# A change to a kernel

A Trainium2 kernel in raw Bass. Each change is traced through the code before it is run; then its result is given, and at the end why.

## The inputs

From the reference program:

~~~python
D_MODEL = 1024
BATCH = 1
SEQ = 1024
DEPTH = 2
GRID_W = 64
CTX_LEN = 256
HEAD_DIM = 64
ROPE_THETA = 10000.0
ROPE_PAIRS_PER_AXIS = HEAD_DIM // 4
QBLOCK = 128
WINDOW = 128
A_HEADS = 8
A_KV_HEADS = 2
B_HEADS = 4
B_V_DIM = 2 * HEAD_DIM
C_HEADS = 8
C_KV_HEADS = 2
N_BRANCHES = 3
A_WIDTH = A_HEADS * HEAD_DIM
B_WIDTH = B_HEADS * B_V_DIM
C_WIDTH = C_HEADS * HEAD_DIM
Q_SIZES = (A_HEADS * HEAD_DIM, B_HEADS * 2 * HEAD_DIM, C_HEADS * HEAD_DIM, N_BRANCHES * D_MODEL)
KV_SIZES = (A_KV_HEADS * HEAD_DIM, A_KV_HEADS * HEAD_DIM, B_HEADS * 2 * HEAD_DIM, B_HEADS * B_V_DIM,
            C_KV_HEADS * HEAD_DIM, C_KV_HEADS * HEAD_DIM)
Q_COLS = sum(Q_SIZES)
IN_COLS = Q_COLS + sum(KV_SIZES)
N_GROUPS = 4
EXPERTS_PER_GROUP = 8
N_EXPERTS = N_GROUPS * EXPERTS_PER_GROUP
TOP_K = 2
EXPERT_HIDDEN = D_MODEL // 2
N_MOD = 6
EPS = 1e-6
NEG_INF = -1e30
kernel_name = "hybrid_diffusion_backbone_ctx_prefix"
~~~

The reference program's inputs, by name, type and shape:

~~~text
x: float32 [1, 1024, 1024]
c: float32 [1, 1024]
ctx: float32 [1, 256, 1024]
c_ctx: float32 [1024]
w_ada: float32 [2, 1024, 6144]
b_ada: float32 [2, 6144]
w_in: float32 [2, 1024, 6144]
a_qnorm: float32 [2, 64]
a_knorm: float32 [2, 64]
b_qnorm: float32 [2, 64]
b_knorm: float32 [2, 64]
c_qnorm: float32 [2, 64]
c_knorm: float32 [2, 64]
lambda_q1: float32 [2, 64]
lambda_k1: float32 [2, 64]
lambda_q2: float32 [2, 64]
lambda_k2: float32 [2, 64]
b_subln: float32 [2, 128]
c_sink: float32 [2, 8]
w_branch_a: float32 [2, 512, 1024]
w_branch_b: float32 [2, 512, 1024]
w_branch_c: float32 [2, 512, 1024]
w_out: float32 [2, 1024, 1024]
w_router_group: float32 [2, 1024, 4]
w_router_expert: float32 [2, 1024, 32]
w_exp_gate: float32 [2, 32, 1024, 512]
w_exp_up: float32 [2, 32, 1024, 512]
w_exp_down: float32 [2, 32, 512, 1024]
~~~

## The kernel

This version passes the check below. Parts that the changes do not touch are left out, as marked.

~~~python
from collections import namedtuple
from contextlib import ExitStack
import math
import numpy as np
import concourse.bass as bass
from concourse import mybir
P = 128
F32 = mybir.dt.float32
F32R = mybir.dt.float32r
BF16 = mybir.dt.bfloat16
I32 = mybir.dt.int32
U32 = mybir.dt.uint32
# ... lines 13 to 16 left out
DEPTH, D, SEQ, CTX = 2, 1024, 1024, 256
# ... lines 18 to 31 left out
NG, EG, NE, EH = 4, 8, 32, 512
# ... lines 33 to 35 left out
    def __init__(self, sem, slots=0, unit=1):
        self.sem, self.slots, self.unit = sem, slots, unit
    def done(self, g):
        return (g + (1 + self.slots)) * self.unit
# ... lines 40 to 43 left out
def later(g, lag):
    return not isinstance(g, int) or g >= lag
# ... lines 46 to 77 left out
def stage_modulation(nc, io, scr):
    GROUPS, STRIPS, RING = DEPTH * N_MOD * D // 2048, 4, 12
    with Stage(nc, "modulation") as st:
# ... lines 81 to 85 left out
        acc = [st.ps(f"mod_acc{b}", [P, 512]) for b in range(2)]
# ... lines 87 to 95 left out
        with nc.Block() as block:
# ... lines 97 to 124 left out
            def _(pe):
                pe.wait_ge(silu.sem, silu.done(0))
                for g in range(GROUPS):
                    if later(g, 2):
                        pe.wait_ge(add.sem, add.done((g - 2) * STRIPS + STRIPS - 1))
                    for k in range(KD):
                        i = g * KD + k
                        pe.wait_ge(w_in[i % RING].sem, w_in[i % RING].done(i // RING))
                        for j in range(STRIPS):
                            m = pe.matmul(acc[g % 2][32 * j:32 * j + 2, :], sT[:, k, :],
# ... lines 135 to 137 left out
            def _(dve):
                dve.wait_ge(b_in.sem, b_in.done(GROUPS * STRIPS - 1))
                for g in range(GROUPS):
# ... lines 141 to 143 left out
                    for j in range(STRIPS):
                        q = slice(32 * j, 32 * j + 2)
                        dve.tensor_tensor(row[g % 2][q, :], acc[g % 2][q, :], bias[q, g, :], ALU.add
# ... lines 147 to 161 left out
def project_heads(nc, io, scr, l, nq, st, inner, ident, hT):
# ... lines 163 to 189 left out
    acc = [st.ps(f"proj_acc{b}", [P, 512], inner) for b in range(4)]
# ... lines 191 to 223 left out
    def exists(p):
        return not isinstance(p, int) or 0 <= p <= 5
# ... lines 226 to 231 left out
    def table_of(kind, p, s, which, n):
        row = min(tile_of(p, s), NL)
        if isinstance(kind, int):
            tb = table[:, kind, row, which, :]
        else:
            tb = table[:, ds(kind, 1), row, which, :].rearrange("p o d -> p (o d)")
        return tb.unsqueeze(1).to_broadcast([P, n, HD])
    w_in = io["w_heads"][l].rearrange("(k p) n -> p k n", p=P)
    with nc.Block() as block:
        @block.sync
        def _(sp):
# ... lines 243 to 284 left out
            def body(p):
                for s in range(steps(p)):
# ... lines 287 to 297 left out
                    if s in (3, 6) and exists(p + 1):
                        load(p + 1, s // 6)
                    q, r = lagged(p, s - 3)
                    if exists(q):
# ... lines 302 to 310 left out
        def _(act):
            def split(p, hf):
# ... lines 313 to 315 left out
                act.copy(w_split[hf][:, 0, :, :], w_raw[hf][:, :, :]).then_inc(w_hi.sem, 1)
            def stage_heads(p, s):
# ... lines 318 to 321 left out
                act.copy(staged[b][:, :, :], turn[b][:, :].rearrange("p (h n) -> p h n", h=4)).then_inc(ev.sem, 1)
            def round_heads(p, s):
# ... lines 324 to 327 left out
                act.copy(halves[b][:, :, 0, :], turned[b][:, :].rearrange("p (h d) -> p h d", h=4)
# ... lines 329 to 336 left out
            def norm_hi(t):
                act.wait_ge(ntr.sem, ntr.done(t))
                act.copy(hT[:, 0, :, t * P:(t + 1) * P], acc_h[:, :].rearrange("p (k n) -> p k n", k=KD)
                         ).then_inc(nhi.sem, 1)
            def body(p):
                for s in range(steps(p)):
# ... lines 343 to 350 left out
                    if s == steps(p) // 2 + 2 and exists(p + 1):
                        split(p + 1, 0)
                    q, r = lagged(p, s - 2)
                    lag = exists(q) and not is_value(q, r)
                    if is_value(p, s):
# ... lines 356 to 363 left out
                        act.copy(v_staged[b][:, :], acc[s % 4][:, 0:HALF]).then_inc(v_ev.sem, 1)
# ... lines 365 to 368 left out
                    act.activation(square[b][:, :], acc[s % 4][:, 0:HALF], ACT.Square).then_inc(sq.sem, 1)
# ... lines 370 to 372 left out
                    if exists(q1):
# ... lines 374 to 382 left out
        def _(dve):
# ... lines 384 to 415 left out
            def body(p):
                for s in range(steps(p)):
# ... lines 418 to 425 left out
                    if s == steps(p) // 2 + 2 and exists(p + 1):
# ... lines 427 to 438 left out
                    if exists(q):
# ... lines 440 to 445 left out
                    dve.tensor_tensor(normed[b][:, :].rearrange("p (h d) -> p h d", h=4),
                                      acc[s % 4][:, 0:HALF].rearrange("p (h d) -> p h d", h=4),
# ... lines 448 to 464 left out
        def _(pool):
# ... lines 466 to 475 left out
            def body(p):
                for s in range(steps(p)):
# ... lines 478 to 494 left out
                    if exists(q):
# ... lines 496 to 507 left out
        def _(pe):
            def transposes(p, s):
                g, b = first(p) + s, s % 2
                pe.wait_ge(hl.sem, hl.done(g))
                pe.wait_ge(hh.sem, hh.done(g))
                if later(g, 2):
                    pe.wait_ge(ev.sem, ev.done(g - 2))
                for h in range(4):
                    m = pe.transpose(turn[b][:, h * P:(h + 1) * P],
                                     halves[b][:, h, :, :].rearrange("p c d -> p (c d)").bitcast(F32), ident[:, :])
                m.then_inc(tr.sem, 1)
# ... lines 519 to 525 left out
            def body(p):
                for s in range(steps(p)):
# ... lines 528 to 540 left out
                    for i, (a, c) in enumerate(((0, 0), (0, 1), (1, 0))):
                        for k in range(KD):
                            m = pe.matmul(acc[s % 4][:, 0:HALF], hT[:, a, k, t * P:(t + 1) * P],
# ... lines 544 to 547 left out
                    if exists(q) and not is_value(q, r):
# ... lines 549 to 570 left out
Attention = namedtuple("Attention", "sync_first sync sync_last tensor scalar vector gpsimd qk pv yd last y_out")
AttentionBuffers = namedtuple("AttentionBuffers", "const_in ident keys queries values probs probsT out stat scores acc "
                              "halves halves_out")
def attend_gqa(nc, io, scr, l, nq, st, shared, banded, first=None, before_it=None):
    q_slot, k_slot, v_col, y_col = (16, SLOT_CK, P, 2 * 512) if banded else (0, SLOT_AK, 0, 0)
    NS = 2 * nq
    tag = "c" if banded else "a"
    ident, keys, queries, values, probs, probsT, out, stat, scores, acc, halves, halves_out = (
        shared.ident, shared.keys, shared.queries, shared.values, shared.probs, shared.probsT, shared.out,
        shared.stat, shared.scores, shared.acc, shared.halves, shared.halves_out)
    k_in, q_in, v_in, y_out = ([st.dma(f"{tag}_{n}{b}") for b in range(2)] for n in (
        "keys_loaded", "queries_loaded", "values_loaded", "out_stored"))
    qk, mx, nb, ex, tr, ca, cv, pv, hc, tb, sm, rc, yd = (st.event(f"{tag}_{n}") for n in (
# ... lines 584 to 594 left out
    steps = [Step(s % nq, banded) for s in range(NS)]
# ... lines 596 to 599 left out
    def wait_copied(eng, i, s):
        if exists(i):
            eng.wait_ge(ca.sem, ca.done(i * NS + s))
            if by_dve(i, s) is not None:
                eng.wait_ge(cv.sem, cv.done(by_dve(i, s)))
    def before(i, s):
        return (i, s) if s >= 0 else (i - 1, s + NS)
    def exists(i):
        return not isinstance(i, int) or i >= 0
# ... lines 609 to 623 left out
    def loads(sp):
        def load(i, b):
            if isinstance(i, int) and i == 0 and first:
                sp.wait_ge(first.qk.sem, first.qk.done(4 * NS - 1))
                sp.wait_ge(first.pv.sem, first.pv.done(4 * NS - 1))
            if not isinstance(i, int) or i > 0:
                sp.wait_ge(qk.sem, qk.done((i - 1) * NS + (b + 1) * nq - 1))
            for half in range(2):
                for rep in range(2):
                    sp.dma_start(keys[b][rep * HD:(rep + 1) * HD, half, :].bitcast(F32),
                                 scr["qk"][ds(i // 2 + k_slot, 1), half * HD:(half + 1) * HD, :].rearrange(
                                     "o p n -> (o p) n")).then_inc(k_in[b].sem, 16)
            sp.dma_start(queries[b][:, :].bitcast(F32),
                         scr["qk"][ds(i * 2 + b + q_slot, 1), :, :].rearrange("o p n -> (o p) n")
                         ).then_inc(q_in[b].sem, 16)
            if not isinstance(i, int) or i > 0:
                sp.wait_ge(pv.sem, pv.done((i - 1) * NS + (b + 1) * nq - 1))
            sp.dma_start(values[b][:, :, :], scr["v"].rearrange("(t p) n -> p t n", p=P)[
                :, :, ds(v_col + (i // 2) * HD, HD)]).then_inc(v_in[b].sem, 16)
        def store(i, b):
            sp.wait_ge(yd.sem, yd.done(i * NS + (b + 1) * nq - 1))
            sp.dma_start(scr["y"][0:nq * P, :].rearrange("(t p) n -> p t n", p=P)[
                :, :, ds(y_col + (i * 2 + b) * HD, HD)], out[b][:, :, :]).then_inc(y_out[b].sem, 16)
        return load, store
    def sync_first(sp):
        load, _ = loads(sp)
        if banded:
            sp.dma_start(band[:, :, :], io["k_band"]).then_inc(band_in.sem, 16)
            sp.dma_start(sink[:, :], io["c_sink"][l].partition_broadcast(P)).then_inc(band_in.sem, 16)
        load(0, 0)
        load(0, 1)
    def sync(sp):
        load, store = loads(sp)
        def body(i):
            if exists(i - 1):
                store(i - 1, 1)
                load(i, 1)
            store(i, 0)
            if not isinstance(i, int) or i < 3:
                load(i + 1, 0)
        body(0)
        with sp.Fori(1, 3) as i:
            body(i)
        body(3)
        store(3, 1)
    def sync_last(sp):
        for b in range(2):
            sp.wait_ge(y_out[b].sem, y_out[b].done(3))
    def tensor(pe):
        def transposes(i, s):
            g, b, sx = i * NS + s, s % 2, steps[s]
            pe.wait_ge(ex.sem, ex.done(g))
            for j in range(sx.n):
                m = pe.transpose(scores[b][:, j * P:(j + 1) * P], probs[b][:, j * P:(j + 1) * P], ident[:, :])
            m.then_inc(tr.sem, 1)
        def sum_values(i, s):
            g, b, sx, hb = i * NS + s, s % 2, steps[s], s // nq
            wait_copied(pe, i, s)
            if later(g, 2):
                pe.wait_ge(yd.sem, yd.done(g - 2))
            if s % nq == 0:
                pe.wait_ge(v_in[hb].sem, v_in[hb].done(i))
            for j, kt in enumerate(sx.tiles):
                half = slice(j % 2 * HD, (j % 2 + 1) * HD)
                m = pe.matmul(acc[b][half, 0:P], values[hb][:, kt, :], probsT[b][:, j, :],
                              start=(j < 2), stop=(j >= sx.n - 2))
            m.then_inc(pv.sem, 1)
        def turn_back(i, s):
            g, b = i * NS + s, s % 2
            pe.wait_ge(hc.sem, hc.done(g))
            pe.matmul(acc[b][:, P:P + HD], halves_out[b][:, :], halves[:, :], start=True, stop=True
                      ).then_inc(tb.sem, 1)
        def body(i):
            for s in range(NS):
                g, b, hb, sx = i * NS + s, s % 2, s // nq, steps[s]
                if s % nq == 0:
                    pe.wait_ge(k_in[hb].sem, k_in[hb].done(i * 4 + 3))
                    pe.wait_ge(q_in[hb].sem, q_in[hb].done(i))
                wait_copied(pe, *before(i, s - 2))
                for col, a, n in sx.runs:
                    masked = sx.mask0 is not None and a < NL
                    for half in range(2):
                        m = pe.matmul(scores[b][:, col:col + n * P], queries[hb][:, sx.t * P:(sx.t + 1) * P],
                                      keys[hb][:, half, a * P:(a + n) * P], start=(half == 0),
                                      stop=(half == 1 and not masked))
                    if masked:
                        m = pe.matmul(scores[b][:, col:col + n * P], ident_r[:, :],
# ... lines 711 to 722 stand in the diff
        if banded:
            pe.wait_ge(const_split.sem, const_split.done(1))
            pe.wait_ge(before_it.yd.sem, before_it.yd.done(before_it.last))
        else:
            pe.wait_ge(const_in.sem, const_in.done(0))
            pe.wait_ge(halves_ready.sem, halves_ready.done(0))
        bodies(pe, body)
        turn_back(3, NS - 3)
        transposes(3, NS - 1)
        sum_values(3, NS - 2)
        sum_values(3, NS - 1)
        turn_back(3, NS - 2)
        turn_back(3, NS - 1)
    def scalar(act):
        def copy_out(i, s):
            g, b, n = i * NS + s, s % 2, steps[s].by_act
            act.wait_ge(tr.sem, tr.done(g))
            if later(g, 2):
# ... lines 741 to 752 stand in the diff
                act.activation(probs[b][:, 0:sx.n * P], scores[b][:, sx.cols], ACT.Exp, scale=SCORE_SCALE,
                               bias=stat[:, s % 4, 1:2], accum_out=stat[:, s % 4, 2:3]).then_inc(ex.sem, 1)
                if banded:
                    act.activation(stat[:, s % 4, 4:5], sink[:, ds(i * 2 + s // nq, 1)], ACT.Exp,
                                   bias=stat[:, s % 4, 1:2]).then_inc(es.sem, 1)
# ... lines 758 to 764 stand in the diff
            if n == n1:
                return
            dve.wait_ge(tr.sem, tr.done(g))
            if later(g, 2):
# ... lines 769 to 780 stand in the diff
                dve.wait_ge(es.sem, es.done(g))
                dve.tensor_tensor(stat[:, k, 5:6], stat[:, k, 2:3], stat[:, k, 4:5], ALU.add
                                  ).then_inc(sm.sem, 1)
                dve.wait_ge(sm.sem, sm.done(g))
            total = 5 if banded else 2
            dve.reciprocal(stat[:, k, 3:4], stat[:, k, total:total + 1]).then_inc(rc.sem, 1)
            dve.wait_ge(rc.sem, rc.done(g))
            dve.wait_ge(tb.sem, tb.done(g))
            if s % nq == 0 and exists(i - 1):
                dve.wait_ge(y_out[hb].sem, y_out[hb].done(i - 1))
            elif s % nq == 0 and first:
                dve.wait_ge(first.y_out[hb].sem, first.y_out[hb].done(3))
            dve.tensor_scalar(out[hb][:, s % nq, :], acc[b][:, P:P + HD], stat[:, k, 3:4], None, ALU.mult
                              ).then_inc(yd.sem, 1)
        def body(i):
            for s in range(NS):
                g, b, k, sx = i * NS + s, s % 2, s % 4, steps[s]
                dve.wait_ge(qk.sem, qk.done(g))
                dve.tensor_reduce(stat[:, k, 0:1], scores[b][:, sx.cols], AX.X, ALU.max).then_inc(mx.sem, 1)
                dve.wait_ge(mx.sem, mx.done(g))
                if banded:
                    dve.tensor_scalar(stat[:, k, 1:2], stat[:, k, 0:1], -SCORE_SCALE,
                                      neg_sink[:, ds(i * 2 + s // nq, 1)], ALU.mult, ALU.min
                                      ).then_inc(nb.sem, 1)
                else:
                    dve.tensor_scalar(stat[:, k, 1:2], stat[:, k, 0:1], -SCORE_SCALE, None, ALU.mult
                                      ).then_inc(nb.sem, 1)
                q, r = before(i, s - 1)
                if exists(q):
                    copy_out(q, r)
# ... lines 811 to 819 stand in the diff
            dve.tensor_copy(band_r[:, :, :], band[:, :, :]).then_inc(const_split.sem, 1)
            dve.tensor_scalar(neg_sink[:, :], sink[:, :], -1.0, None, ALU.mult).then_inc(const_split.sem, 1)
            dve.wait_ge(const_split.sem, const_split.done(2))
        else:
            dve.wait_ge(const_in.sem, const_in.done(0))
            dve.tensor_tensor(halves[:, :], ident[:, 0:HD], ident[:, HD:P], ALU.add).then_inc(halves_ready.sem, 1)
# ... lines 826 to 833 stand in the diff
def lambda_init(l):
    return 0.8 - 0.6 * math.exp(-0.3 * l)
def attend_b(nc, io, scr, l, nq, st, shared, before_it):
    NH, VD = 4, 2 * HD
    ident = shared.ident
    keys = st.sb("b_keys", [P, 2, 2, 2, T], F32R)
    values = st.sb("b_values", [P, 2, NT, VD])
    out = st.sb("b_out", [P, 2, nq, VD])
    queries = st.sb("b_queries", [P, 2, T], F32R)
    p0 = [st.sb(f"p0_{b}", [P, T]) for b in range(2)]
    p1 = [st.sb(f"p1_{b}", [P, T]) for b in range(2)]
    probsT = [st.sb(f"b_probsT{b}", [P, NT, P]) for b in range(2)]
    lam_in = st.sb("lambda_vectors", [P, 4, HD])
    lam_mul = st.sb("lambda_products", [P, 2, HD])
    lam = st.sb("lambda", [P, 8])
    stat = st.sb("b_stat", [P, 2, 12])
    scores, acc = shared.scores, shared.acc
    lam_ld = st.dma("lambdas_loaded")
    k_in, v_in, y_out = st.dma("b_keys_loaded"), st.dma("b_values_loaded"), st.dma("b_out_stored", 2)
    q_in = [st.dma(f"b_queries_loaded{b}") for b in range(2)]
    qk = [st.event(f"b_scores_done{c}") for c in range(2)]
    mx = [st.event(f"b_row_max{c}") for c in range(2)]
    nb = [st.event(f"b_bias_ready{c}") for c in range(2)]
    ex = [st.event(f"b_exp_done{c}") for c in range(2)]
    lm, cf, df, tr, ca, pv, rc, yd = (
        st.event("lambda_step"), st.event("coefficient_step"), st.event("b_difference"),
        st.event("b_probs_transposed"), st.event("b_copied_out"), st.event("b_values_summed"),
        st.event("b_reciprocal"), st.event("b_out_ready"))
    dd, p1_scaled = st.event("difference_by_dve"), st.event("p1_scaled")
    taken = st.event("pool_waits_taken")
    steps = [Step(t, False) for t in range(nq)]
    def before(n, s):
        return (n, s) if s >= 0 else (n - 1, s + nq)
    def exists(n):
        return not isinstance(n, int) or n >= 0
    def heads(eng, body):
        body(0)
        with eng.Fori(1, NH) as n:
            body(n)
    def loads(sp):
        def load_kv(n, par, prev):
            if prev is not None:
                sp.wait_ge(qk[1].sem, qk[1].done(prev * nq + nq - 1))
            for half in range(2):
                for rep in range(2):
                    for c in range(2):
                        sp.dma_start(keys[rep * HD:(rep + 1) * HD, ds(par, 1), c, half, :].rearrange(
                                         "p o n -> p (o n)").bitcast(F32),
                                     scr["qk"][ds(n * 2 + (SLOT_BK + c), 1), half * HD:(half + 1) * HD, :
                                               ].rearrange("o p n -> (o p) n")).then_inc(k_in.sem, 16)
            if prev is not None:
                sp.wait_ge(pv.sem, pv.done(prev * nq + nq - 1))
            sp.dma_start(values[:, ds(par, 1), :, :].rearrange("p o t n -> p (o t) n"),
                         scr["v"].rearrange("(t p) n -> p t n", p=P)[:, :, ds(n * VD + 2 * P, VD)]
                         ).then_inc(v_in.sem, 16)
        def load_q(n, half):
            a, b = (0, nq // 2 * P) if half == 0 else (nq // 2 * P, nq * P)
            if not isinstance(n, int) or n > 0:
                sp.wait_ge(qk[1].sem, qk[1].done((n - 1) * nq + b // P - 1))
            sp.dma_start(queries[:, :, a:b].bitcast(F32), scr["qk"][ds(n * 2 + 8, 2), :, a:b].rearrange(
                "c p n -> p c n")).then_inc(q_in[half].sem, 16)
        def store(n):
            sp.wait_ge(yd.sem, yd.done(n * nq + nq - 1))
            sp.dma_start(scr["y"][0:nq * P, :].rearrange("(t p) n -> p t n", p=P)[
                :, :, ds(512 + n * VD, VD)],
                out[:, ds(n % 2, 1), :, :].rearrange("p o t n -> p (o t) n")).then_inc(y_out.sem, 16)
        return load_kv, load_q, store
    def sync_first(sp):
        load_kv, load_q, _ = loads(sp)
        y_out.credit(sp)
        for j, name in enumerate(("lambda_q1", "lambda_q2", "lambda_k1", "lambda_k2")):
            sp.dma_start(lam_in[:, j, :], io[name][l].partition_broadcast(P)).then_inc(lam_ld.sem, 16)
        load_kv(0, 0, None)
        load_q(0, 0)
        load_q(0, 1)
        load_kv(1, 1, None)
    def sync(sp):
        load_kv, load_q, store = loads(sp)
        load_q(1, 0)
        load_q(1, 1)
# ... lines 914 to 922 left out
    def tensor(pe):
        def transposes(n, s):
            g, b, sx = n * nq + s, s % 2, steps[s]
            pe.wait_ge(df.sem, df.done(g))
            pe.wait_ge(dd.sem, dd.done(g))
            if not isinstance(g, int) or g < NH * nq - 1:
                pe.wait_ge(ex[0].sem, ex[0].done(g + 1))
            else:
                pe.wait_ge(ex[1].sem, ex[1].done(g - 1))
            for j in range(sx.n):
                m = pe.transpose(scores[1 - b][:, j * P:(j + 1) * P], p0[b][:, j * P:(j + 1) * P], ident[:, :])
            m.then_inc(tr.sem, 1)
        def sum_values(n, s):
# ... lines 936 to 941 left out
            for j, kt in enumerate(sx.tiles):
                v = values[:, ds(n % 2, 1), kt, :].rearrange("p o n -> p (o n)")
                m = pe.matmul(acc[b][:, 0:VD], probsT[b][:, j, :], v, start=(j == 0), stop=(j == sx.n - 1))
            m.then_inc(pv.sem, 1)
# ... lines 946 to 953 left out
        def body(n):
            for s in range(nq):
# ... lines 956 to 966 left out
                q, r = before(n, s - 2)
                if exists(q):
                    sum_values(q, r)
                q, r = before(n, s - 1)
                if exists(q):
# ... lines 972 to 977 left out
    def scalar(act):
        def copy_out(n, s):
            g, b, w = n * nq + s, s % 2, steps[s].n
            act.wait_ge(tr.sem, tr.done(g))
            if later(g, 2):
                act.wait_ge(pv.sem, pv.done(g - 2))
            act.copy(probsT[b][:, 0:w, :], scores[1 - b][:, 0:w * P].rearrange("p (j n) -> p j n", n=P)
# ... lines 985 to 991 left out
        def body(n):
            for s in range(nq):
# ... lines 994 to 1001 left out
                q, r = before(n, s - 1)
                if exists(q):
# ... lines 1004 to 1008 left out
    def vector(dve):
# ... lines 1010 to 1031 left out
        def finish(n, s):
            g, b = n * nq + s, s % 2
            dve.wait_ge(pv.sem, pv.done(g))
            if s == 0:
                dve.wait_ge(y_out.sem, y_out.free(n))
            dve.tensor_scalar(out[:, ds(n % 2, 1), s, :].rearrange("p o n -> p (o n)"), acc[b][:, 0:VD],
                              stat[:, b, 8:9], None, ALU.mult).then_inc(yd.sem, 1)
        def body(n):
            for s in range(nq):
                q, r = before(n, s - 1)
                if exists(q):
# ... lines 1043 to 1045 left out
                q, r = before(n, s - 2)
                if exists(q):
# ... lines 1048 to 1073 left out
    return Attention(sync_first, sync, sync_last, tensor, scalar, vector, gpsimd, qk, pv, yd, NH * nq - 1, y_out)
def stage_attend(nc, io, scr, l, nq):
    with Stage(nc, f"attend{l}") as st:
        shared = AttentionBuffers(
# ... lines 1078 to 1082 left out
            st.sb("two_identities", [P, HD]), [st.sb(f"halves_out{b}", [P, P]) for b in range(2)])
# ... lines 1084 to 1114 left out
def stage_merge(nc, io, scr, l, nq):
# ... lines 1116 to 1120 left out
    with Stage(nc, f"merge{l}") as st:
# ... lines 1122 to 1134 left out
        acc = st.ps("acc", [P, 6, 512])
# ... lines 1136 to 1168 left out
        with nc.Block() as block:
# ... lines 1170 to 1216 left out
            def _(act):
                def split(c, f, b):
                    if c < len(chunks):
# ... lines 1220 to 1222 left out
                        act.copy(w_split[b][:, 0, :, :], w_raw[b][:, :, :]).then_inc(wh.sem, 1)
# ... lines 1224 to 1231 left out
                def round_y(c, number, i, j):
# ... lines 1233 to 1235 left out
                    act.copy(yT[:, 0, j * KB:(j + 1) * KB, i * P:(i + 1) * P],
                             turn[number % 2][:, :].rearrange("p (j n) -> p j n", n=P)).then_inc(yh.sem, 1)
                def body(c, f):
                    w = chunks[c][1] * P
                    for b in range(3):
# ... lines 1241 to 1248 left out
                        act.activation(gate[b][:, 0:w], acc[:, b, 0:w], ACT.Sigmoid).then_inc(sg.sem, 1)
# ... lines 1250 to 1255 left out
                    act.copy(m_split[:, 0, 0:w], m_sum[:, 0:w]).then_inc(mh.sem, 1)
# ... lines 1257 to 1265 left out
            def _(dve):
# ... lines 1267 to 1293 left out
                def body(c, f):
                    w = chunks[c][1] * P
                    for b in range(3):
# ... lines 1297 to 1309 left out
                        if b == 0:
                            if not isinstance(f, int) or f + c * KD > 0:
                                dve.wait_ge(ml.sem, ml.done(f + c * KD - 1))
                            dve.tensor_tensor(m_sum[:, 0:w], gate[b][:, 0:w], acc[:, 3 + b, 0:w], ALU.mult
                                              ).then_inc(pt.sem, 1)
                            continue
                        dve.tensor_tensor(part[:, 0:w], gate[b][:, 0:w], acc[:, 3 + b, 0:w], ALU.mult
# ... lines 1317 to 1335 left out
            def _(pe):
                PASSES = ((0, 0), (1, 0), (0, 1))
                def gate_pass(c, f, b, i):
                    w, (a, x) = chunks[c][1] * P, PASSES[i]
                    for k in range(KD):
                        m = pe.matmul(acc[:, b, 0:w], w_split[b][:, a, k, :], hT[:, x, k, 0:w],
# ... lines 1342 to 1344 left out
                def branch(c, f, b):
                    w = chunks[c][1] * P
                    for i, (a, x) in enumerate(PASSES):
                        for k in range(KB):
                            m = pe.matmul(acc[:, 3 + b, 0:w], w_split[b][:, a, KD + k, :], yT[:, x, b * KB + k, 0:w],
# ... lines 1350 to 1416 left out
def output_and_route(nc, io, scr, l, nq, st, inner, ident, logits):
# ... lines 1418 to 1431 left out
    acc = [st.ps(f"out_acc{b}", [P, D], inner) for b in range(2)]
# ... lines 1433 to 1449 left out
    with nc.Block() as block:
# ... lines 1451 to 1491 left out
        def _(act):
            def copy(t, b):
                act.wait_ge(tr.sem, tr.done(t))
                if later(t, 2):
                    act.wait_ge(lm.sem, lm.done(t - 2))
                act.copy(hT[b][:, :, :], acc_t[:, :].rearrange("p (k n) -> p k n", k=KD)).then_inc(cp.sem, 1)
            def body(p, who):
                for b in range(2):
                    t = p * 2 + b
                    if not isinstance(t, int) or t > 0:
                        copy(t - 1, 1 - b)
# ... lines 1503 to 1508 left out
            for k in range(KD):
                act.wait_ge(w_in[k % RAW].sem, w_in[k % RAW].done(k // RAW))
                act.copy(w[:, 0, k, :], w_raw[k % RAW][:, :]).then_inc(wh.sem, 1)
            pairs(act, body)
            copy(nq - 1, 1)
# ... lines 1514 to 1516 left out
        def _(dve):
# ... lines 1518 to 1521 left out
            def body(p, who):
                for b in range(2):
# ... lines 1524 to 1527 left out
                    dve.tensor_tensor(o[b][:, :], acc[b][:, :], gate[:, who, :], ALU.mult).then_inc(gd.sem, 1)
# ... lines 1529 to 1558 left out
        def _(pe):
            PASSES = ((0, 0), (0, 1), (1, 0))
            def first_output():
                pe.wait_ge(m_in[0].sem, m_in[0].done(1))
                for k in range(KD):
                    pe.wait_ge(wl.sem, wl.done(k))
                    for hf in range(D // 512):
                        for i, (a, c) in enumerate(PASSES):
                            m = pe.matmul(acc[0][:, hf * 512:(hf + 1) * 512], mT[0][:, a, k, :],
# ... lines 1568 to 1570 left out
            def output(p, b):
# ... lines 1572 to 1575 left out
                for hf in range(D // 512):
                    for i, (a, c) in enumerate(PASSES):
                        for k in range(KD):
                            m = pe.matmul(acc[b][:, hf * 512:(hf + 1) * 512], mT[b][:, a, k, :],
# ... lines 1580 to 1582 left out
            def transposes(t, b):
                pe.wait_ge(hd.sem, hd.done(t))
                if later(t, 1):
                    pe.wait_ge(cp.sem, cp.done(t - 1))
                for k in range(KD):
                    m = pe.transpose(acc_t[:, k * P:(k + 1) * P], h[b][:, k * P:(k + 1) * P], ident[:, :])
                m.then_inc(tr.sem, 1)
# ... lines 1590 to 1618 left out
def deal_rows(nc, io, scr, l, nq, st, inner, logits, row_of, weight, jobs, more_pairs, raw, raw_in):
# ... lines 1620 to 1640 left out
    acc = st.ps("rank_acc", [P, nq + 1, NE], inner)
# ... lines 1642 to 1645 left out
    with nc.Block() as block:
# ... lines 1647 to 1657 left out
        def _(dve):
# ... lines 1659 to 1701 left out
            step(dve.tensor_copy(base[:, :], acc[:, nq, :]))
# ... lines 1703 to 1710 left out
            step(dve.tensor_scalar(place[:, :, :], acc[:, 0:nq, :], float(P), None, ALU.is_ge))
            step(dve.tensor_tensor(place[:, :, :], place[:, :, :],
                                   base[:, :].unsqueeze(1).to_broadcast([P, nq, NE]), ALU.mult))
            step(dve.tensor_tensor(place[:, :, :], acc[:, 0:nq, :], place[:, :, :], ALU.add))
# ... lines 1715 to 1738 left out
        def _(pe):
            pe.wait_ge(dv.sem, dv.done(marks["both"] - 1))
            for t in range(nq + 1):
                for u in range(min(t, nq - 1) + 1):
                    m = pe.matmul(acc[:, t, :], (earlier_b if u == t else ones_b)[:, :], both_b[:, u, :],
# ... lines 1744 to 1764 left out
def run_experts(nc, io, scr, l, nq, st, inner, ident, jobs, more_pairs, raw, raw_in):
# ... lines 1766 to 1806 left out
    with nc.Block() as block:
# ... lines 1808 to 1853 left out
        def _(act):
            n_pairs = load_count(act)
            def split(n, g):
                if later(g, 1):
                    act.wait_ge(products[n].sem, products[n].done(g - 1))
                for half in range(2):
                    act.wait_ge(raw_in[n][half].sem, raw_in[n][half].done(g))
                    act.copy(w[n][:, 0, half, :], raw[n][:, half, :]).then_inc(w_hi[n].sem, 1)
            def rows_hi(g):
# ... lines 1863 to 1865 left out
                act.copy(xT[:, 0, :, :], acc_x[:, :].rearrange("p (k n) -> p k n", n=P)).then_inc(xh.sem, 1)
            def result(g, b, i):
# ... lines 1868 to 1870 left out
                act.copy(y[b][:, :], acc_y[:, :]).then_inc(yd.sem, 1)
                act.wait_ge(yd.sem, yd.done(g))
                act.dma_start(scr["ye"][ds(g * P, P), :], y[b][:, :]).then_inc(y_out[b].sem, 16)
            def body(i, last):
                for b in range(2):
# ... lines 1876 to 1887 left out
                    act.copy(hT[:, 0, :, :], acc_h[:, :].rearrange("p (k n) -> p k n", n=P)).then_inc(hh.sem, 1)
# ... lines 1889 to 1931 left out
        def _(pe):
# ... lines 1933 to 1940 left out
            def into_hidden(n, acc, g):
                for half in range(2):
                    wait_split(pe, n, half, g)
                    for i, (a, c) in enumerate(PASSES):
                        for k in range(KD // 2):
                            m = pe.matmul(acc[:, :], xT[:, a, half * (KD // 2) + k, :],
# ... lines 1947 to 2121 left out
~~~

## The check

Each version is built for the chip and then run in the instruction-level simulator with its race detector on. The run must end, and the outputs must be finite and agree with the reference within bounds. A version can fail by a data race, a semaphore race, a deadlock, NaN or inf, wrong values, a read of memory that it has not written, or a refusal by the build. The simulator fills memory that was never written with NaN and refuses most reads of bytes that still belong to an earlier tile. The race detector takes semaphore waits and drains, with what follows from them, as order. Queue order serves between TensorE's matmuls and transposes, except in the row-tile case below; on another engine it does not order a compute instruction's write after an earlier compute instruction's read, whatever the distance. It also counts as data races, when nothing orders them, two engines on one PSUM bank and 32-partition quadrant, reads included; two matmuls from different row tiles of one tiling mode into one bank and quadrant; and two Pool instructions in which different Q7 cores both read or both write the same 16 partitions, the cores being counted from each operand's start partition. A wait on an engine's compute instruction covers its earlier compute instructions. Most reads of SBUF or PSUM bytes last written under another tensor's name are refused, padding included.

## Change 1, to the kernel above

~~~diff
--- before.py
+++ after.py
@@ -711,12 +711,12 @@
                                       band_r[:, sx.mask0:sx.mask0 + n, :].rearrange("p t n -> p (t n)"),
                                       start=False, stop=True)
                 m.then_inc(qk.sem, 1)
+                q, r = before(i, s - 1)
+                if exists(q):
+                    transposes(q, r)
                 q, r = before(i, s - 3)
                 if exists(q):
                     turn_back(q, r)
-                q, r = before(i, s - 1)
-                if exists(q):
-                    transposes(q, r)
                 q, r = before(i, s - 2)
                 if exists(q):
                     sum_values(q, r)
@@ -741,12 +741,21 @@
                 act.wait_ge(pv.sem, pv.done(g - 2))
             act.copy(probsT[b][:, 0:n, :], scores[b][:, 0:n * P].rearrange("p (j n) -> p j n", n=P)
                      ).then_inc(ca.sem, 1)
+        def copy_halves(i, s):
+            g, b = i * NS + s, s % 2
+            act.wait_ge(pv.sem, pv.done(g))
+            if later(g, 2):
+                act.wait_ge(tb.sem, tb.done(g - 2))
+            act.copy(halves_out[b][:, :], acc[b][:, 0:P]).then_inc(hc.sem, 1)
         def body(i):
             for s in range(NS):
                 g, b, sx = i * NS + s, s % 2, steps[s]
                 q, r = before(i, s - 1)
                 if exists(q):
                     copy_out(q, r)
+                q, r = before(i, s - 3)
+                if exists(q):
+                    copy_halves(q, r)
                 act.wait_ge(nb.sem, nb.done(g))
                 if later(g, 2):
                     act.wait_ge(tr.sem, tr.done(g - 2))
@@ -758,7 +767,10 @@
         if banded:
             act.wait_ge(band_in.sem, band_in.done(1))
         bodies(act, body)
+        copy_halves(3, NS - 3)
         copy_out(3, NS - 1)
+        copy_halves(3, NS - 2)
+        copy_halves(3, NS - 1)
     def vector(dve):
         def copy_out(i, s):
             g, b, n, n1 = i * NS + s, s % 2, steps[s].by_act, steps[s].n
@@ -769,12 +781,6 @@
                 dve.wait_ge(pv.sem, pv.done(g - 2))
             dve.tensor_copy(probsT[b][:, n:n1, :], scores[b][:, n * P:n1 * P].rearrange(
                 "p (j n) -> p j n", n=P)).then_inc(cv.sem, 1)
-        def copy_halves(i, s):
-            g, b = i * NS + s, s % 2
-            dve.wait_ge(pv.sem, pv.done(g))
-            if later(g, 2):
-                dve.wait_ge(tb.sem, tb.done(g - 2))
-            dve.tensor_copy(halves_out[b][:, :], acc[b][:, 0:P]).then_inc(hc.sem, 1)
         def finish(i, s):
             g, b, hb, k = i * NS + s, s % 2, s // nq, s % 4
             if banded:
@@ -811,9 +817,6 @@
                 q, r = before(i, s - 3)
                 if exists(q):
                     finish(q, r)
-                q, r = before(i, s - 2)
-                if exists(q):
-                    copy_halves(q, r)
         if banded:
             dve.wait_ge(band_in.sem, band_in.done(1))
             dve.tensor_copy(ident_r[:, :], ident[:, :]).then_inc(const_split.sem, 1)
@@ -826,8 +829,6 @@
         bodies(dve, body)
         copy_out(3, NS - 1)
         finish(3, NS - 3)
-        copy_halves(3, NS - 2)
-        copy_halves(3, NS - 1)
         finish(3, NS - 2)
         finish(3, NS - 1)
     return Attention(sync_first, sync, sync_last, tensor, scalar, vector, gpsimd, qk, pv, yd, 4 * NS - 1, y_out)
~~~

### Trace

1. Hunks in order.
 - Tensor `body`: `transposes(s-1)` (scores[b], probs) moves ahead of `turn_back(s-3)` (acc[b] columns P:P+HD, halves_out, waits hc).
 - Scalar: gains `copy_halves` (reads acc[b][:, 0:P], writes halves_out[b], waits pv and tb, increments hc), called at s-3 after `copy_out(s-1)`.
 - Scalar tail: copy_halves(NS-3), copy_out(NS-1), copy_halves(NS-2), copy_halves(NS-1).
 - Vector: the definition, the s-2 call and the two tail calls go.

2. Operand legality. `act.copy(halves_out[b][:, :], acc[b][:, 0:P])` reads PSUM and writes SBUF, 128 by 128; the Trainium skill's PSUM page lets ScalarE read PSUM. `act.copy(probsT...)` has the same form. No new tensor appears, so space is unchanged.

3. Can the first trips deadlock?
 - s=0: PE does qk(0); DVE nb(0); ACT ex(0).
 - s=1: PE does qk(1), then transposes(0) after ex(0). ACT copy_out(0) after tr(0), then ex(1).
 - s=2: PE does transposes(1), then sum_values(0) after ca(0)/cv(0), giving pv(0).
 - s=3: PE does qk(3) after copied(1), transposes(2) after ex(2), then turn_back(0) waiting hc(0). ACT at s=3: copy_out(2) after tr(2), which PE has already issued, then copy_halves(0) after pv(0). hc(0) arrives.
 With the old PE order, turn_back(0) would have stood ahead of transposes(2) while ACT's copy_halves(0) stood behind copy_out(2); the move removes that cycle.

4. Middle trip s. copy_halves(s-3) needs pv(s-3), from PE trip s-1, and tb(s-5), from trip s-2; both are earlier. DVE gives nb(s) before `finish(s-3)`, which needs tb(s-3) in PE trip s. PE sum_values(s-2) needs yd(s-4), from DVE trip s-1. Every edge points backward. At an i boundary `before` gives (i-1, s-3+NS) and the global g stays consecutive, so the same holds in the Fori.

5. Tail. Does turn_back(NS-3), still ahead of transposes(NS-1) there, bring the cycle back? ACT's tail puts copy_halves(NS-3) before copy_out(NS-1), and its waits pv(NS-3) and tb(NS-5) are met inside the body. Then transposes(NS-1) after ex, sum_values(NS-2) after ca(NS-2) and yd(NS-4), copy_out(NS-1), finish(NS-3) after tb(NS-3), sum_values(NS-1) after yd(NS-3). copy_halves(NS-2) has pv(NS-2) and tb(NS-4); copy_halves(NS-1) has pv(NS-1) and tb(NS-3). All progress; hc counts NS per trip, as before.

6. PSUM bank of acc[b]: does ACT meet PE or DVE there? turn_back(g-2) precedes sum_values(g) in the PE queue, and finish(g-2) is before it by `pe.wait_ge(yd.sem, yd.done(g - 2))`; ACT then waits pv(g). After it, turn_back(g) waits hc(g), finish(g) waits tb(g), sum_values(g+2) waits yd(g). One chain orders all.

7. Could acc[0] and acc[1] share a bank, so that ACT's copy collides with the other parity? The allocation line is left out. In the passing code finish(g) on DVE has no order against sum_values(g+1) on PE, so a shared bank would already have raced there; the two banks are distinct.

8. halves_out[b]: the write at g waits tb(g-2), which covers the PE read and, through hc(g-2), the earlier ACT write. For g=0,1 of the banded pass the tb wait is skipped, yet pv(0) and pv(1) on PE follow the first pass's last turn_back, so that read is covered.

9. Waits lost on DVE: pv(s-2) and tb(s-4) at trip end. copy_out keeps its own pv(g-2); finish keeps tb(g), which follows pv(g). Does rewriting stat[:, k, 3:4] four steps on still follow the read in finish(g-4)? PE takes yd(g-4) in sum_values(g-2), trip g; DVE then waits qk(g+3). It is ordered.

10. Order lost by PE's move: transposes(s-1) no longer follows the hc(s-3) wait. It overwrites scores read by reduce(s-1) and exp(s-1); ex(s-1) follows nb(s-1), which follows the reduce. probs is rewritten only after `tr.done(g - 2)`. That is enough.

11. hc now has ACT as its only incrementer and PE as its only printed waiter, with cumulative values; no second source of increments is left, so no semaphore race. The copied values are the same fp32 numbers.

12. Weighing: no fault found. The riskiest new access is ACT's read of acc[b] beside PE and DVE; `act.wait_ge(pv.sem, pv.done(g))` and PE's hc wait in turn_back close it. The deadlock danger is closed by the swapped PE order and by ACT's tail order. The forecast is a pass.

Verdict before the run: it passes the check (chance of passing: 93 in 100).

### Result

The version passed the check. It also gave the right result on a Trainium2 chip.

## Why change 1 passed

A near version deadlocked:

~~~text
DeadlockException: Deadlock detected!
simulate(): machine quiescent with 15 timeline(s) still parked — deadlock:
  Core 0: PE waits for ACT, ACT waits for PE.
  The program has branches, so an instruction said to be still to come may never run.
  Core 0: PE is stuck at I-8976 (Matmult, kernel.py:694): attend0_a_halves_copied (Sem179) is 77 and must be >= 78. ACT I-11206 (TensorCopy, kernel.py:749) would add 1, but comes 3 instructions after I-11202, where ACT is stuck; 2 more instructions would add to it.
[cut]
~~~

From that version to this one:

~~~diff
--- before.py
+++ after.py
@@ -768,7 +768,8 @@
             act.wait_ge(band_in.sem, band_in.done(1))
         bodies(act, body)
+        copy_halves(3, NS - 3)
         copy_out(3, NS - 1)
-        for s in range(NS - 3, NS):
-            copy_halves(3, s)
+        copy_halves(3, NS - 2)
+        copy_halves(3, NS - 1)
     def vector(dve):
         def copy_out(i, s):
~~~

The place easiest to break is the tail after the last `body`. PE runs `turn_back(3, NS - 3)` before `transposes(3, NS - 1)`, and ACT's `copy_out(3, NS - 1)` waits for that transpose. The line `copy_halves(3, NS - 3)` stands ahead of `copy_out(3, NS - 1)` on ACT, so PE's wait on hc is met first. Its own waits, pv(NS-3) and tb(NS-5), come from PE's last two body trips.

The near version put all three `copy_halves` behind `copy_out(3, NS - 1)`. Its message shows the cycle: `attend0_a_halves_copied` stands at 77 and PE needs 78. Three increments were still to come, so the total is 80 = 4 * NS and NS is 20. The value 78 is `hc.done(g)` for g = 77 = 3 * 20 + 17, the step NS-3. The missing copy is I-11206, behind I-11202, likely the tr wait in `copy_out(3, NS - 1)`; the message does not name that semaphore. The deciding rule comes from the code and the message: each engine stops at an unmet wait and reaches nothing behind it.

In the body the swap of `transposes` ahead of `turn_back` does the same work. The new ACT read of acc[b] is closed by `act.wait_ge(pv.sem, pv.done(g))` and by PE's wait on hc in `turn_back`.

The trace in hindsight. The forecast was right, and step 5 decided it: it asked whether the tail brings the cycle back and closed it by the place of `copy_halves(NS-3)`. The near run shows exactly that cycle when the call stands later. Step 3 found the same hazard in the body.

One statement is false. Step 5 says "hc counts NS per trip, as before". The first body gives NS-3 = 17 and before the change gave NS-2 = 18; the two middle trips and the last give 20 each, and the tail 3. The total of 80 is unaffected.

Step 7 inferred separate banks from the passing code, the allocation line being left out. The pass agrees with that inference, and settles that the waits in steps 6 and 8 to 10 satisfy the checker.

To carry over. When a copy that PE waits for moves to another engine's queue, compare the order of the two queues in the tail after the loop as well as in the body: the copy must stand ahead of any wait on work that PE issues after its own wait.
